# A change to a kernel

A Trainium2 kernel in Tile. Each change is traced through the code before it is run; then its result is given, and at the end why.

## The inputs

From the reference program:

~~~python
D_MODEL = 1024
BATCH = 1
SEQ = 2048
DEPTH = 1
DN_HEADS = 8
DN_HEAD_DIM = 128
DN_WIDTH = DN_HEADS * DN_HEAD_DIM
DN_CONV = 3
DN_CHUNK = 64
HY_WIDTH = 1024
HY_CONV = 3
HY_POS_DIM = 33
HY_FILTER_HIDDEN = 64
HY_MIN_DECAY = 3.07
HY_MAX_DECAY = 15.35
NORM_EPS = 1e-6
IN_SIZES = (3 * DN_WIDTH, DN_WIDTH, 2 * DN_HEADS, 2 * DN_HEADS,
            3 * HY_WIDTH, HY_WIDTH, 2 * D_MODEL)
IN_WIDTH = 4 * DN_WIDTH + 4 * DN_HEADS + 4 * HY_WIDTH + 2 * D_MODEL
kernel_name = "hybrid_gdn_hyena_parallel_encoder"
_drawn_inputs = setup_inputs
def setup_inputs(seed: int = 0) -> dict:
    key = jax.random.key(seed)
    ks = jax.random.split(key, 24)
    f32 = jnp.float32
    nrm = lambda k, shape, scale: jax.random.normal(k, shape, f32) * scale
    Dp = DEPTH
    x = jax.random.normal(ks[0], (BATCH, SEQ, D_MODEL), f32)
    norm_in_w = 1.0 + nrm(ks[1], (Dp, D_MODEL), 0.02)
    w_in = nrm(ks[2], (Dp, D_MODEL, IN_WIDTH), D_MODEL ** -0.5)
    dn_conv_w = nrm(ks[3], (Dp, DN_CONV, 3 * DN_WIDTH), DN_CONV ** -0.5)
    dn_a_log = jnp.log(jax.random.uniform(ks[4], (Dp, 2, DN_HEADS), f32, 1.0, 16.0))
    dt = jnp.exp(jax.random.uniform(ks[5], (Dp, 2, DN_HEADS), f32, math.log(1e-3), math.log(1e-1)))
    dn_dt_bias = dt + jnp.log(-jnp.expm1(-dt))
    dn_norm_w = 1.0 + nrm(ks[6], (Dp, DN_HEAD_DIM), 0.02)
    hy_conv_w = nrm(ks[7], (Dp, HY_CONV, 3 * HY_WIDTH), HY_CONV ** -0.5)
    hy_w1 = nrm(ks[8], (Dp, HY_POS_DIM, HY_FILTER_HIDDEN), HY_POS_DIM ** -0.5)
    hy_b1 = nrm(ks[9], (Dp, HY_FILTER_HIDDEN), 0.02)
    hy_w2 = nrm(ks[10], (Dp, HY_FILTER_HIDDEN, HY_FILTER_HIDDEN), HY_FILTER_HIDDEN ** -0.5)
    hy_b2 = nrm(ks[11], (Dp, HY_FILTER_HIDDEN), 0.02)
    hy_w3 = nrm(ks[12], (Dp, HY_FILTER_HIDDEN, 2 * HY_WIDTH), 0.1 * HY_FILTER_HIDDEN ** -0.5)
    hy_freq = 1.0 + nrm(ks[13], (Dp, HY_FILTER_HIDDEN), 0.02)
    base_decay = jnp.log(jnp.linspace(HY_MIN_DECAY, HY_MAX_DECAY, HY_WIDTH, dtype=f32))
    hy_log_decay = jnp.tile(base_decay, 2)[None, :] + nrm(ks[14], (Dp, 2 * HY_WIDTH), 0.05)
    hy_bias = nrm(ks[15], (Dp, HY_WIDTH), 0.1)
    w_dn_out = nrm(ks[16], (Dp, DN_WIDTH, D_MODEL), DN_WIDTH ** -0.5)
    w_hy_out = nrm(ks[17], (Dp, HY_WIDTH, D_MODEL), HY_WIDTH ** -0.5)
    w_out = nrm(ks[18], (Dp, D_MODEL, D_MODEL), D_MODEL ** -0.5)
    norm_out_w = 1.0 + nrm(ks[19], (D_MODEL,), 0.02)
    return {"x": x, "norm_in_w": norm_in_w, "w_in": w_in, "dn_conv_w": dn_conv_w,
            "dn_a_log": dn_a_log, "dn_dt_bias": dn_dt_bias, "dn_norm_w": dn_norm_w,
            "hy_conv_w": hy_conv_w, "hy_w1": hy_w1, "hy_b1": hy_b1, "hy_w2": hy_w2,
            "hy_b2": hy_b2, "hy_w3": hy_w3, "hy_freq": hy_freq, "hy_log_decay": hy_log_decay,
            "hy_bias": hy_bias, "w_dn_out": w_dn_out, "w_hy_out": w_hy_out, "w_out": w_out,
            "norm_out_w": norm_out_w}
def setup_inputs(seed=0):
    import zlib
    import numpy as np
    out = dict(_drawn_inputs(seed))
    spreads = {}
    factors = {'norm_in_w': 3.9,
     'dn_norm_w': 64.0,
     'hy_b1': 7.012,
     'hy_b2': 6.454,
     'hy_freq': 8.0,
     'norm_out_w': 8.045,
     'dn_a_log': 3.807,
     'dn_dt_bias': 2.7}
    for name, (base, spread) in spreads.items():
        noise = np.random.default_rng([zlib.crc32(name.encode()), seed]).standard_normal(out[name].shape)
        drawn = base * np.exp(spread * noise) if base else spread * noise
        out[name] = __import__('jax').numpy.asarray(drawn.astype(out[name].dtype))
    for name, factor in factors.items():
        out[name] = (out[name] * factor).astype(out[name].dtype)
    return out
~~~

## The kernel

This version passes the check below. Parts that the changes do not touch are left out, as marked.

~~~python
import math
from contextlib import ExitStack
from functools import partial
import numpy as np
import concourse.bacc as _bacc
import concourse.bass as bass
import concourse.tile as _tile
from concourse import mybir
from concourse.bass_utils import run_bass_kernel_spmd as _run
F32 = mybir.dt.float32
F32R = mybir.dt.float32r
AF = mybir.ActivationFunctionType
ALU = mybir.AluOpType
AX = mybir.AxisListType
PSUM = bass.MemoryType.PSUM
# ... lines 16 to 18 left out
D = 1024
H = 8
NCH = 16
EPS = 1e-6
# ... lines 23 to 25 left out
def _fft_consts():
# ... lines 27 to 29 left out
    co = np.zeros((64, 2, 32))
# ... lines 31 to 138 left out
class K:
# ... lines 140 to 142 left out
        self.later = []
# ... lines 144 to 161 left out
    def split(self, h, l, src, eng_h=None, eng_l=None):
        nc = self.nc
        if eng_h == "act":
            nc.scalar.activation(h, src, AF.Copy)
        else:
            (eng_h or nc.vector).tensor_copy(h, src)
        (eng_l or nc.gpsimd).tensor_tensor(l, src, h.bitcast(F32), op=ALU.subtract)
    def mm3(self, ps, ah, al, bh, bl, first=True, last=True):
        nc = self.nc
        nc.tensor.matmul(ps, lhsT=ah, rhs=bh, start=first, stop=False)
        nc.tensor.matmul(ps, lhsT=ah, rhs=bl, start=False, stop=False)
        nc.tensor.matmul(ps, lhsT=al, rhs=bh, start=False, stop=last)
# ... lines 174 to 179 left out
        self.ident = t[:, 3]
        self.eps = pool.tile([128, 1], F32, name="eps")
        nc.vector.memset(self.eps, EPS)
    def sin(self, pool, y):
        nc = self.nc
        P, N = y.shape
        k = pool.tile([P, N], F32, name="rk", tag=f"rk{P}")
# ... lines 187 to 196 left out
    def filt_hidden(self, pp, hd_dram, zeros):
        nc, tc, A = self.nc, self.tc, self.A
        N = 256
        with tc.tile_pool(name="fh", bufs=1, side="right") as cp:
# ... lines 201 to 217 left out
            for ck in range(L * 2 // N + 1):
# ... lines 219 to 229 left out
                if prev is not None:
# ... lines 231 to 237 left out
                    for d in range(2):
                        ps_, cs = slice(64 * d, 64 * d + 64), slice(32 * d, 32 * d + 32)
# ... lines 240 to 247 left out
    def filt_taps(self, pp, hd_dram, rk_dram):
        nc, tc, A = self.nc, self.tc, self.A
        N = 256
        with tc.tile_pool(name="ft", bufs=1, side="right") as cp:
# ... lines 252 to 259 left out
            for i in range(4 * 32 + 1):
                if i < 4 * 32:
                    c, p = i // 32, i % 32
                    cs = slice(N * c, N * c + N)
# ... lines 264 to 291 left out
                if prev is not None:
                    qp, qcs, qh, ql = prev
                    pk = pp.tile([128, N], F32, name="pk", tag="fb")
# ... lines 295 to 301 left out
    def filt_freq(self, pp, rk_dram, kf_dram):
        nc, tc, A = self.nc, self.tc, self.A
        rk = rk_dram.rearrange("a (b s) c -> (a b) s c", s=32)
        N = 256
        with tc.tile_pool(name="kf", bufs=4, side="right") as cp:
            prev = None
            for i in range(4 * 32 + 1):
                if i < 4 * 32:
                    s, c = i // 4, i % 4
                    cs = slice(N * c, N * c + N)
# ... lines 312 to 321 left out
                if prev is not None:
                    qs, qcs, qm, qh, ql = prev
                    pk = pp.tile([128, N], F32, name="pk", tag="fa" if i % 2 else "fb")
# ... lines 325 to 331 left out
    def conv_freq(self, pp, ru_dram, kf_dram, r2_dram):
        nc, tc, A = self.nc, self.tc, self.A
        sl = lambda t: t.rearrange("a (b s) c -> (a b) s c", s=32)
        ru, r2 = sl(ru_dram), sl(r2_dram)
        lo, hi = HALF
        N = 512
        per = D // N
        with tc.tile_pool(name="cf", bufs=1) as cp:
            T = lambda n, dt, b: cp.tile([128, N], dt, name=n, bufs=b)
            ms, st = {}, {}
            def fetch(i):
                s, c = i // per, i % per
                cs = slice(N * c, N * c + N)
# ... lines 345 to 363 left out
            def spectrum(i):
                s, c = i // per, i % per
                cs = slice(N * c, N * c + N)
# ... lines 367 to 379 left out
                (nc.vector if i % 3 == 0 else nc.gpsimd).tensor_tensor(y, y, y2, op=ALU.add)
                yh, yl = self.slot(29 + i % 3)
                self.split(yh, yl, y, eng_h="act", eng_l=nc.vector)
# ... lines 383 to 386 left out
                ev = T("ev", F32, 2)
                nc.scalar.activation(ev, pi, AF.Copy)
                self.store(r2[:, s, cs], ev)
# ... lines 390 to 394 left out
            for i in range(n + 4):
                if i + 2 < n:
                    fetch(i + 2)
                if i < n:
                    gs.append(spectrum(i))
# ... lines 400 to 406 left out
    def conv_back(self, pp, r2_dram, xz_dram, yg_dram, cbs):
        nc, tc, A = self.nc, self.tc, self.A
        with tc.tile_pool(name="cb", bufs=2) as cp:
# ... lines 410 to 431 left out
                ps = pp.tile([128, 8, 64], F32, name="py", tag=("fa", "fb")[i % 2])
# ... lines 433 to 440 left out
    def prep_h(self, xp, pp, nw, q):
# ... lines 442 to 444 left out
        S = [128, 4, 256]
        x = []
        for i in range(2):
            t = xp.tile(S, F32, name=f"x{i}", bufs=2)
            self.load(t, A["xt"][:, 4 * i:4 * i + 4, ts_])
            x.append(t)
        yield
        sq = xp.tile(S, F32, name="sq")
        nc.scalar.activation(sq, x[0], AF.Square)
        s2 = xp.tile(S, F32, name="s2")
        nc.vector.tensor_tensor(s2, x[1], x[1], op=ALU.mult)
        sq = [sq, s2]
        if q >= 2:
            nc.gpsimd.tensor_tensor(sq[0], sq[0], sq[1], op=ALU.add)
            sq = sq[:1]
        ps = pp.tile([128, 256], F32, name="ss")
        for i, t in enumerate(sq):
            for k in range(4):
                nc.tensor.matmul(ps, lhsT=self.ones, rhs=t[:, k], start=i + k == 0, stop=(i, k) == (len(sq) - 1, 3))
        rb = xp.tile([128, 256], F32, name="rb", bufs=2)
        nc.scalar.activation(rb, ps, AF.Sqrt, scale=1.0 / D, bias=self.eps)
        nc.vector.reciprocal(rb, rb)
        for i in range(2):
# ... lines 468 to 471 left out
            eng = dict(eng_h="act", eng_l=nc.vector if i else nc.gpsimd)
            if q < 4:
                self.split(*[t[q // 2][:, ks, os_] for t in self.big], hf, **eng)
            else:
                for k in range(4):
                    self.split(*[t[q // 2][4 * i + k][:, os_] for t in (self.hh, self.hl)], hf[:, k], **eng)
    def start(self, sz_dram, consts):
        tc, A = self.tc, self.A
        with tc.tile_pool(name="x", bufs=1, side="right") as xp, tc.tile_pool(name="xw", bufs=4, side="right") as wp, \
                tc.tile_pool(name="xpp", bufs=2, space=PSUM) as pp, tc.tile_pool(name="xpj", bufs=4, space=PSUM) as pj:
# ... lines 482 to 489 left out
            for h in range(1, 4):
                w.append(self.load_w(wp, A["wb"][24 + h]))
# ... lines 492 to 507 left out
    def z_out(self, pool, h, q, ps, sz_dram):
        nc = self.nc
        r = pool.tile([128, 512], F32, name="th", bufs=3)
        nc.scalar.activation(r, ps, AF.Tanh, scale=0.5)
        nc.vector.scalar_tensor_tensor(r, r, 1.0, ps, op0=ALU.add, op1=ALU.mult)
        nc.vector.tensor_scalar(r, r, self.dnw, None, op0=ALU.mult)
        self.store(sz_dram[h, :, 512 * q:512 * q + 512], r)
    def load_w(self, wp, src):
        wh = wp.tile([128, 8, 128], F32R, name="wh")
        wl = wp.tile([128, 8, 128], F32R, name="wl")
        for i in range(2):
            ks = slice(4 * i, 4 * i + 4)
            raw = wp.tile([128, 4, 128], F32, name="wraw", bufs=1)
            self.load(raw, src[:, ks])
            self.split(wh[:, ks], wl[:, ks], raw)
        return wh, wl
    def proj(self, pp, w, q):
        ps = pp.tile([128, 512], F32, name="pj")
        self.products(ps, w, q)
        if len(self.later) > self.lag:
            self.later.pop(0)()
        return ps
    def products(self, ps, w, q, ts_=slice(0, 512)):
        for k in range(8):
            for j, (a, b) in enumerate(((w[0], self.hh[q]), (w[0], self.hl[q]), (w[1], self.hh[q]))):
                self.nc.tensor.matmul(ps, lhsT=a[:, k], rhs=b[k][:, ts_], start=k == 0 and j == 0, stop=k == 7 and j == 2)
                self.tick()
    def conv_in(self, pool, tag, prev, ps, q, cw, out):
        nc = self.nc
        p = pool.tile([128, 514], F32, name=f"{tag}_p", tag=f"{tag}_p", bufs=2)
        nc.scalar.activation(p[:, 1:513], ps, AF.Copy)
        nc.scalar.activation(out, ps, AF.Copy, scale=cw[:, 1:2])
# ... lines 540 to 547 left out
    def conv_out(self, p, cw, out):
        nc = self.nc
        nc.vector.scalar_tensor_tensor(out, p[:, 0:512], cw[:, 0:1], out, op0=ALU.mult, op1=ALU.add)
        nc.vector.scalar_tensor_tensor(out, p[:, 2:514], cw[:, 2:3], out, op0=ALU.mult, op1=ALU.add)
    def quarters(self, wp, pp, pool, src, cw, tag, done, w=None):
# ... lines 553 to 564 left out
    def hyena_in(self, wp, pp, tp, ru_dram, xz_dram):
        nc, tc, A = self.nc, self.tc, self.A
        cw = self.chy
        with tc.tile_pool(name="hy", bufs=1) as hp:
# ... lines 569 to 572 left out
            self.split(*fau, fa)
            for cb in range(8):
# ... lines 575 to 585 left out
                for q in range(4):
                    cur = []
                    for j in range(2):
                        ps = self.proj(pp, pair[j], q)
                        o = hp.tile([128, 512], F32, name=f"o{j}", bufs=2)
                        cur.append((self.conv_in(hp, f"h{j}", prev and prev[j][0], ps, q, cws[j], o), o))
# ... lines 592 to 598 left out
                def turn(u, ut, g):
                    pt = tp.tile([128, 4, 128], F32, name="pt")
                    for j in range(4):
                        nc.tensor.transpose(pt[:, j], u[:, 128 * (4 * g + j):128 * (4 * g + j) + 128], self.ident)
                    ut[g] = [hp.tile([128, 4, 128], F32R, name=f"ut{n}", bufs=2) for n in "hl"]
                    self.split(*ut[g], pt, eng_h="act", eng_l=nc.vector)
                def first(ut, cb, g, p):
                    pt = tp.tile([128, 4, 128], F32, name="pt")
                    self.mm3(pt, fau[0][:, p], fau[1][:, p], *ut[g])
                    ev = hp.tile([128, 4, 128], F32, name="ev", bufs=2)
                    nc.scalar.activation(ev, pt, AF.Copy)
                    self.store(ru_dram[8 * g + p:8 * g + 8:2, :, 128 * cb:128 * cb + 128].rearrange("a p c -> p a c"), ev)
                self.later += [lambda: None, partial(turn, u, ut, 0)]
                for g in range(4):
                    if g < 3:
                        self.later.append(partial(turn, u, ut, g + 1))
                    self.later += [partial(first, ut, cb, g, 0), partial(first, ut, cb, g, 1)]
# ... lines 616 to 622 left out
                for q in range(4):
# ... lines 624 to 628 left out
                    nc.scalar.activation(sz, ps, AF.Tanh, scale=0.5)
                    nc.vector.scalar_tensor_tensor(sz, sz, 1.0, ps, op0=ALU.add, op1=ALU.mult)
# ... lines 631 to 634 left out
            while self.later:
                self.later.pop(0)()
    def gates_in(self, pp, tp, cr_dram):
        nc, tc, A = self.nc, self.tc, self.A
        with tc.tile_pool(name="ba", bufs=2, side="right") as dp:
            raw = dp.tile([128, 8, 32], F32, name="baw", bufs=1)
            self.load(raw, A["wba"])
            wb = dp.tile([128, 8, 2, 32], F32R, name="wba", bufs=1)
            self.split(wb[:, :, 0], wb[:, :, 1], raw)
            i2 = dp.tile([64, 32], F32, name="i2", bufs=1)
            nc.vector.tensor_tensor(i2, self.ident[:64, :32], self.ident[:64, 32:64], op=ALU.add)
            pba = tp.tile([128, NCH, 32], F32, name="pba", tag="pt")
            for q in range(4):
# ... lines 648 to 653 left out
                bt = dp.tile([64, 512], F32, name="bt")
                nc.scalar.activation(bt, ps, AF.Copy)
                for j in range(4):
                    nc.tensor.matmul(pba[:, 4 * q + j], lhsT=bt[:, 128 * j:128 * j + 128], rhs=i2, start=True, stop=True)
            self.gates_small(dp, pba)
            mid = dp.tile([128, 2, 128], F32, name="mid", bufs=1)
            self.load(mid, A["mid"])
            ps = tp.tile([128, 2, H, NCH], F32, name="pcum", tag="pt")
            for d in range(2):
                nc.tensor.matmul(ps[:, d], lhsT=mid[:, d], rhs=self.g[:, :, 8 * d:8 * d + 8].rearrange("p c h -> p h c"), start=True, stop=True)
            nc.scalar.activation(self.cum, ps, AF.Copy)
            pt = tp.tile([128, 2, 128], F32, name="pcr", tag="pt")
            for d in range(2):
                nc.tensor.transpose(pt[:, d], self.cum[:, d].rearrange("p h c -> p (h c)"), self.ident)
            cr = dp.tile([128, 2, 128], F32, name="cr", bufs=1)
            nc.scalar.activation(cr, pt, AF.Copy)
            self.store(cr_dram.rearrange("d r t -> r d t"), cr)
    def delta_in(self, wp, pp, tp, kvq, sqd, sz_dram, ready):
        nc, tc, A = self.nc, self.tc, self.A
        cw = self.cdn
        self.lag = 1
        with tc.tile_pool(name="di", bufs=2) as dp:
            def sums(h, r, sh, sl, q):
                ps = tp.tile([1, 512], F32, name="pss", tag="pt")
                nc.tensor.matmul(ps, lhsT=self.onesr, rhs=sh, start=True, stop=False)
                nc.tensor.matmul(ps, lhsT=self.onesr, rhs=sl, start=False, stop=True)
# ... lines 680 to 691 stand in the diff
            def put(h, w, q, t):
                self.store(kvq[h][4 * q:4 * q + 4, :, w].rearrange("c p t -> p c t"), t)
            def done(h, j, q, o):
                r = dp.tile([128, 512], F32, name="th", bufs=3)
                nc.scalar.activation(r, o, AF.Tanh)
                nc.vector.scalar_tensor_tensor(r, r, 1.0, o, op0=ALU.add, op1=ALU.mult)
                if j == 2:
                    self.later.append(partial(turn, h, r, q))
                    return
                put(h, (2, 0)[j], q, r.rearrange("p (c t) -> p c t", c=4))
                if j == 0:
                    nc.gpsimd.tensor_tensor(r, r, r, op=ALU.mult)
                    sh = dp.tile([128, 512], F32R, name="sh", bufs=1)
                    sl = dp.tile([128, 512], F32R, name="sl", tag="sq", bufs=1)
# ... lines 706 to 712 stand in the diff
            self.gran = 4
            for h in range(4, 8):
                w = self.load_w(wp, A["wb"][24 + h])
                for q in range(4):
                    self.z_out(dp, h, q, self.proj(pp, w, q), sz_dram)
            while self.later:
                self.later.pop(0)()
        self.lag = 0
    def gate_out(self, wp, pp, dp, gt_dram, bs):
        nc, A = self.nc, self.A
        w = [self.load_w(wp, A["wb"][64 + b]) for b in bs]
        for q in range(4):
            for b, wb in zip(bs, w):
                ps = self.proj(pp, wb, q)
                th = dp.tile([128, 512], F32, name="th")
                nc.scalar.activation(th, ps, AF.Tanh, scale=0.5)
                self.store(gt_dram[b, :, 512 * q:512 * q + 512], th)
                yield
    def gates_small(self, dp, pba):
        nc, A = self.nc, self.A
        V = nc.vector
        S = [128, NCH, 16]
        def tmp(n):
            return dp.tile(S, F32, name=n, bufs=1)
# ... lines 737 to 739 left out
        nc.scalar.activation(e, e, AF.Exp, scale=-1.0)
        V.tensor_scalar(r, e, 1.0, None, op0=ALU.add)
        V.reciprocal(r, r)
# ... lines 743 to 745 left out
        al = dp.tile([128, 16], F32, name="al", bufs=1)
        self.load(al, A["alog"].broadcast_to([128, 16]))
        db = dp.tile([128, 16], F32, name="db", bufs=1)
        self.load(db, A["dtb"].broadcast_to([128, 16]))
        nc.scalar.activation(al, al, AF.Exp)
        bc = lambda t: t.rearrange("p (a b) -> p a b", a=1).broadcast_to(S)
        V.tensor_tensor(y, pba[:, :, 16:32], bc(db), op=ALU.add)
        nc.scalar.activation(e, y, AF.Abs)
        nc.scalar.activation(e, e, AF.Exp, scale=-1.0)
        V.tensor_scalar(r, e, 2.0, None, op0=ALU.add)
        V.reciprocal(r, r)
        V.tensor_tensor(r, e, r, op=ALU.mult)
        V.tensor_tensor(e, r, r, op=ALU.mult)
        V.tensor_scalar(m, e, 2.0 / 19, 2.0 / 17, op0=ALU.mult, op1=ALU.add)
        for n in (15, 13, 11, 9, 7, 5, 3, 1):
            V.tensor_tensor(m, m, e, op=ALU.mult)
            V.tensor_scalar(m, m, 2.0 / n, None, op0=ALU.add)
        V.tensor_tensor(m, m, r, op=ALU.mult)
        V.tensor_scalar(y, y, 0.0, None, op0=ALU.max)
        V.tensor_tensor(y, y, m, op=ALU.add)
# ... lines 766 to 777 left out
        self.load(self.dnw, A["dnw"])
        nc.vector.tensor_scalar(self.dnw, self.dnw, 0.5, None, op0=ALU.mult)
    def delta_scalars(self, pool):
        S = [128, NCH, 16]
        self.mhalf = pool.tile([128, 4], F32, name="mhalf")
        self.nc.vector.memset(self.mhalf, -0.5)
# ... lines 784 to 790 stand in the diff
        self.load(self.msr, self.A["masks"][:, 0:2])
    def corr(self, P, pp, h, kvq, dg, c32, c64, ep, cr):
        nc = self.nc
        S4 = [128, 4, 128]
        blk = lambda b: slice(32 * b, 32 * b + 32)
        def fetch(g):
            r = []
            for n, i in (("ka", 0), ("qa", 2)):
                t = P.tile(S4, F32, name=n)
                self.load(t, kvq[h][4 * g:4 * g + 4, :, i].rearrange("c p t -> p c t"))
# ... lines 801 to 816 stand in the diff
                es = [decay(0, d) for d in range(2)]
                yield from self.wait(36)
            for r, n in enumerate("ab"):
                t = pp.tile(S4, F32, name="pk" + n, tag="f" + n)
                for j in range(4):
# ... lines 822 to 841 stand in the diff
                    nc.scalar.activation(od[blk(b)], o[blk(b), :, blk(b)], AF.Copy)
                self.store(dg[d, cs].rearrange("c b j i -> (b j) c i"), od)
                for u, v in PAIRS[d]:
                    self.store(c32[blk(u), cs, blk(v)], o[blk(u), :, blk(v)])
                self.store(c64[HALF[d], cs, HALF[1 - d]], o[HALF[d], :, HALF[1 - d]])
                sg = 1 - 2 * d
                nc.gpsimd.affine_select(e, e, pattern=[[0, 4], [sg, 128]], compare_op=ALU.is_ge, fill=0.0,
                                        base=0, channel_multiplier=-sg)
                nc.vector.tensor_tensor(e, pk[1], e, op=ALU.mult)
                self.store(ep[d, cs, :, 1].rearrange("c p i -> p c i"), e)
                if g < 3:
                    es[d] = decay(g + 1, d)
                yield from self.wait(28 if d else 12)
    def invert32(self, P, dg, nf, tf):
# ... lines 856 to 864 left out
        for j in range(1, 31):
            n = 31 - j
            t = P.tile([128, 240], F32, name="tm")
            tv = t[:, :n * j].rearrange("p (a b) -> p a b", b=j)
            nc.vector.tensor_tensor(tv, x[:, j + 1:, j:j + 1].broadcast_to([128, n, j]),
                                    x[:, j:j + 1, :j].broadcast_to([128, n, j]), op=ALU.mult)
            nc.vector.tensor_tensor(x[:, j + 1:, :j], x[:, j + 1:, :j], tv, op=ALU.add)
# ... lines 872 to 885 left out
    def invert(self, P, pp, Z, nf, tf, c32, c64, ep):
# ... lines 887 to 890 left out
        G, ptw, T = Z
        for g in range(4):
            cs = slice(4 * g, 4 * g + 4)
            Ca, Cb = [P.tile([128, 4, 128], F32, name=n) for n in ("Ca", "Cb")]
            Dm, Em, Sm = [P.tile([128, 4, 32], F32, name=n) for n in ("Dm", "Em", "Sm")]
            self.load(Ca, c32[:, cs])
            self.load(Cb, c64[:, cs])
            for t, f in ((Dm, tf), (Em, nf[1]), (Sm, nf[0])):
                self.load(t, f[cs].rearrange("c b r s -> (b r) c s"))
# ... lines 900 to 903 left out
            for s, t in pairs:
                nc.scalar.activation(ptw[blk(t), :, blk(s)], ps[blk(t)], AF.Copy)
            for b, m in enumerate((Sm, Em, Em, Sm)):
                self.evac(G[blk(b), :, blk(b)], m[blk(b)])
            for b, m in enumerate((Em, Sm, Sm, Em)):
                self.evac(T[blk(b), :, blk(b % 2)], m[blk(b)])
# ... lines 910 to 913 left out
            for b, t, v in ((0, G, 1), (3, G, 2), (1, T, 0), (2, T, 1)):
# ... lines 915 to 917 left out
            for c in range(4):
                nc.tensor.transpose(ps[:, c], G[:, c], self.ident)
# ... lines 920 to 929 left out
            for c in range(4):
                nc.tensor.matmul(ps[:, c], lhsT=p2w[:, c], rhs=T[:, c], start=True, stop=True)
            X = P.tile([128, 4, 64], F32, name="X")
            self.evac(X, ps)
            for d in range(2):
                a, b = HALF[d], HALF[1 - d]
                o = ep[d, cs, :, 0].rearrange("c p i -> p c i")
                self.store(o[a, :, a], G[a, :, a])
                self.store(o[a, :, b], X[a])
                self.store(o[b, :, b], T[b])
            yield from self.wait(6)
    def delta_prep(self, pp, kvq, dg, c32, c64, ep, nf, tf, cr, ready):
        nc = self.nc
        with self.tc.tile_pool(name="co", bufs=1, side="right") as P:
            Z = [P.tile([128, 4, 128], F32, name=n) for n in ("G", "ptw")]
            Z.append(P.tile([128, 4, 64], F32, name="T"))
# ... lines 946 to 948 left out
            def head(h):
                a, b = h % 2, h % n
                yield from self.corr(P, pp, h, kvq, dg[a], c32[b], c64[b], ep[h], cr)
                free.append(h)
# ... lines 953 to 955 left out
            while h < H or gs:
                if h < H and h in ready and h - 1 in free:
                    gs.append(head(h))
                    h += 1
                gs = [g for g in gs if next(g, 1) is None]
                yield
    def chain(self, P, pp, kvq, ep, sqd, sz_dram, og_dram):
        nc = self.nc
# ... lines 964 to 972 stand in the diff
            for m, o in ((self.mi[d], self.eg), (self.msr[:, d], self.es), (self.ones, self.gt)):
                ps = pp.tile([128, NCH, 8], F32, name="cs", tag="tr")
                nc.tensor.matmul(ps, lhsT=m, rhs=g[:, :, ds_], start=True, stop=True)
                nc.scalar.activation(o[:, :, ds_], ps, AF.Exp)
        ops, kts = {}, {}
        at = lambda n, d: (n // NCH, n % NCH if d == 0 else NCH - 1 - n % NCH)
# ... lines 979 to 998 stand in the diff
            self.load(sc, sqd[h, 512 * g:512 * g + 512].rearrange("(c p) -> p c", p=128))
            nc.vector.tensor_scalar(sc, sc, EPS, 128.0 * EPS, op0=ALU.add, op1=ALU.mult)
            nc.vector.scalar_tensor_tensor(sc, msq, 1.0 / 128.0, sc, op0=ALU.mult, op1=ALU.add)
            nc.gpsimd.tensor_tensor(sc, sc, self.mhalf[:, :4], op=ALU.pow)
            z = P.tile([128, 512], F32, name="z")
            self.load(z, sz_dram[h, :, 512 * g:512 * g + 512])
            yield
            for j in range(4):
                nc.scalar.activation(o[:, j], o[:, j], AF.Copy, scale=sc[:, j:j + 1])
            yield
            ps = pp.tile([128, 4, 128], F32, name="tr", tag="tr")
            for j in range(4):
                nc.tensor.transpose(ps[:, j], o[:, j], self.ident)
            og = P.tile([128, 512], F32, name="og")
            nc.vector.tensor_tensor(og, ps.rearrange("p a b -> p (a b)"), z, op=ALU.mult)
            self.store(og_dram[h, :, 512 * g:512 * g + 512], og)
            yield
# ... lines 1016 to 1022 stand in the diff
                St, O, M = [None, None], {}, {}
            if n + 2 < N:
                fetch(n + 2)
            info = []
            for d in range(2):
                c = at(n, d)[1]
                ci = slice(8 * d + h, 8 * d + h + 1)
                k, vr, q, e, p = ops.pop((n, d))
                ps = pp.tile([128, 3, 128], F32, name=f"ch{d}")
                po = pp.tile([128, 2, 128], F32, name="po", bufs=3)
                info.append((c, ci, k, vr, q, e, p, ps, po))
# ... lines 1034 to 1043 left out
                    nc.tensor.matmul(po[:, 0], lhsT=q, rhs=St[d], start=True, stop=True)
            yield
            for d, (c, ci, k, vr, q, e, p, ps, po) in enumerate(info):
                nc.tensor.matmul(ps[:, 1], lhsT=e, rhs=R[d], start=True, stop=True)
                Y[d] = P.tile([128, 128], F32, name=f"Y{d}", bufs=2)
                if d:
# ... lines 1050 to 1057 stand in the diff
                if s < NCH - 1:
                    nc.tensor.matmul(ps[:, 2], lhsT=kt, rhs=Y[d], start=True, stop=True)
                    Sn = P.tile([128, 128], F32, name=f"S{d}", bufs=2)
                    if s:
                        nc.vector.scalar_tensor_tensor(Sn, St[d], self.gt[:, c, ci], ps[:, 2], op0=ALU.mult, op1=ALU.add)
                    else:
                        nc.vector.tensor_copy(Sn, ps[:, 2])
                    St[d] = Sn
            for d, (c, ci, k, vr, q, e, p, ps, po) in enumerate(info):
# ... lines 1067 to 1072 left out
                if s < 8:
                    nc.scalar.activation(o, po[:, 1], AF.Copy)
                else:
                    nc.vector.tensor_tensor(o, po[:, 1], o, op=ALU.add)
                if s:
                    nc.vector.scalar_tensor_tensor(o, po[:, 0], self.eg[:, c, ci], o, op0=ALU.mult, op1=ALU.add)
                if s >= 8:
                    jk = P.tile([128, 128], F32, name="jk")
                    nc.scalar.activation(jk, o, AF.Square, accum_out=M[g][:, j:j + 1])
# ... lines 1082 to 1092 left out
    def evac(self, o, i):
        self.ne = getattr(self, "ne", 0) + 1
        if self.ne % 2:
            self.nc.scalar.activation(o, i, AF.Copy)
# ... lines 1097 to 1100 left out
    def out_w(self, wp, src, i, bufs=1):
        r = [self.slot(i), self.slot(i + 1)]
        for c in range(2):
            raw = wp.tile([128, 512], F32, name="oraw", bufs=bufs)
            self.load(raw, src[:, 512 * c:512 * c + 512])
            self.split(*r[c], raw, eng_h="act")
        return lambda part, k: r[k // 4][part][:, 128 * (k % 4):128 * (k % 4) + 128], r
    def row(self, rp, src, cb, ts_, h, l, bufs=2, tag="rf"):
        f = rp.tile([128, ts_.stop - ts_.start], F32, name=tag, bufs=bufs)
        self.load(f, src[cb, :, ts_])
        self.split(h, l, f, eng_h="act", eng_l=self.nc.vector if cb % 2 else self.nc.gpsimd)
        return h, l
    def dn_rows(self, rp, og_dram, j, cb, bufs=2):
        q = (1, 2, 0, 3)[j]
        return self.row(rp, og_dram, cb, slice(512 * q, 512 * q + 512), *self.slot(16 + (8 * j + cb) % 10), bufs)
    def dn_out(self, w, r, dp, pp, og_dram, yd_dram, after):
        nc = self.nc
        for j in range(4):
            q = (1, 2, 0, 3)[j]
            ts_ = slice(512 * q, 512 * q + 512)
            r = r or [self.dn_rows(dp, og_dram, j, cb, 4) for cb in range(8)]
            for b in range(8):
# ... lines 1123 to 1127 left out
                yd = dp.tile([128, 512], F32, name="yd", bufs=2)
                nc.scalar.activation(yd, ps, AF.Copy)
# ... lines 1130 to 1133 left out
    def hy_out(self, r, weights, pp, yg_dram, gt_dram, yd_dram):
        nc, tc, A = self.nc, self.tc, self.A
        N = 256
        with tc.tile_pool(name="rh", bufs=2) as rp:
# ... lines 1138 to 1143 left out
            self.load(nw, A["nout"].broadcast_to([128, D]))
            def last(t, mh, ml):
# ... lines 1146 to 1149 left out
                sq = rp.tile([128, 2], F32, name="sq")
                for c in range(2):
                    cs = slice(512 * c, 512 * c + 512)
# ... lines 1153 to 1155 left out
                    nc.vector.scalar_tensor_tensor(x[:, cs], ps, 0.5, x[:, cs], op0=ALU.mult, op1=ALU.add)
                    nc.scalar.activation(ps, x[:, cs], AF.Square, accum_out=sq[:, c:c + 1])
                r = rp.tile([128, 1], F32, name="r")
                nc.vector.tensor_tensor(r, sq[:, 0:1], sq[:, 1:2], op=ALU.add)
                nc.scalar.activation(r, r, AF.Sqrt, scale=1.0 / D, bias=self.eps)
                nc.vector.reciprocal(r, r)
# ... lines 1162 to 1164 left out
            for e in range(L // N + 1):
                if e < L // N:
# ... lines 1167 to 1170 left out
                    for b in range(8):
# ... lines 1172 to 1176 left out
                        nc.vector.scalar_tensor_tensor(ex, gt[:, 0], 1.0, ex, op0=ALU.add, op1=ALU.mult)
# ... lines 1178 to 1181 left out
                        nc.vector.scalar_tensor_tensor(t, t, 1.0, ps, op0=ALU.add, op1=ALU.mult)
                        nc.gpsimd.tensor_tensor(t, t, ex, op=ALU.add)
                        self.split(mh[:, b], ml[:, b], t, eng_h="act", eng_l=nc.vector)
# ... lines 1185 to 1190 left out
    def run(self):
        nc, tc, A = self.nc, self.tc, self.A
        with tc.tile_pool(name="dr", bufs=1, space=DRAM) as dr, tc.tile_pool(name="c", bufs=1) as cp:
            T = lambda n, *s: dr.tile(list(s), F32, name=n)
            ru, rk, r2 = T("ru", 32, 128, D), T("rk", 32, 128, D), T("r2", 32, 128, D)
            xz, yg, og, sz = T("xz", 8, 128, L), T("yg", 8, 128, L), T("og", 8, 128, L), T("sz", 8, 128, L)
            yd, hd, gt, kf = T("yd", 8, 128, L), T("hd", 128, 4096), T("gt", 16, 128, L), T("kf", 32, 128, D)
# ... lines 1198 to 1204 stand in the diff
            zeros = [(t[:, 4 * g:4 * g + 4], slice(0, 128), 128) for t in c32 + c64 for g in range(4)]
            zeros += [(ep[h][d, 4 * g:4 * g + 4, HALF[1 - d], 0, HALF[d]].rearrange("c p i -> p c i"), HALF[1 - d], 64)
                      for h in range(H) for d in range(2) for g in range(4)]
            def consts():
                self.consts(cp, None)
                self.small_inputs(cp)
# ... lines 1211 to 1214 left out
            with tc.tile_pool(name="hT", bufs=1) as hp, ExitStack() as right:
                rpool = lambda **k: right.enter_context(tc.tile_pool(bufs=1, side="right", **rt, **k))
# ... lines 1217 to 1221 left out
                with tc.tile_pool(name="w", bufs=2, **rt) as wp:
                    with tc.tile_pool(name="pj", bufs=3, space=PSUM, **rt) as pp:
                        with tc.tile_pool(name="tp", bufs=1, space=PSUM, **rt) as tp:
                            with tc.tile_pool(name="fp1", bufs=2, space=PSUM, **rt) as fp:
                                def filter1():
                                    yield from self.filt_hidden(fp, hd, zeros)
                                    yield from self.filt_taps(fp, hd, rk)
                                    yield from self.filt_freq(fp, rk, kf)
                                self.filler = pace(filter1(), 3, 4)
                                self.hyena_in(wp, pp, tp, ru, xz)
                                self.drain()
                            self.delta_scalars(rpool(name="sc"))
                            self.gates_in(pp, tp, cr)
                            with tc.tile_pool(name="fp2", bufs=1, space=PSUM, **rt) as fp, tc.manual_schedule(engines=PE):
                                ready = set()
                                prep = self.delta_prep(fp, kvq, dg, c32, c64, ep, nf, tf, cr, ready)
                                self.filler = prep
                                self.delta_in(wp, pp, tp, kvq, sqd, sz, ready.add)
                                b = 0
                                with tc.tile_pool(name="go", bufs=2, **rt) as gp:
# ... lines 1242 to 1247 left out
                    with tc.tile_pool(name="ch", bufs=1, side="right", **rt) as P, tc.tile_pool(name="go2", bufs=2, **rt) as gp, \
                            tc.tile_pool(name="chp", bufs=1, space=PSUM, **rt) as cps, \
                            tc.tile_pool(name="pj2", bufs=2, space=PSUM, **rt) as pp, tc.manual_schedule(engines=PE):
                        self.filler = self.chain(P, cps, kvq, ep, sqd, sz, og)
                        self.gran = ((16 - b) * 96 - 10) / (3 * H * NCH)
# ... lines 1253 to 1263 left out
                        r.append(self.dn_rows(stg, og, 0, 7))
                dp = rpool(name="dg")
                with tc.tile_pool(name="opj", bufs=3, space=PSUM, **rt) as pp, \
                        tc.tile_pool(name="ofp", bufs=2, space=PSUM, **rt) as fp, tc.manual_schedule(engines=PE):
# ... lines 1268 to 1271 left out
                    def conv():
                        yield from self.conv_freq(fp, ru, kf, r2)
                        self.gran = 4
                        for i in self.conv_back(fp, r2, xz, yg, range(8)):
# ... lines 1276 to 1278 left out
                            if i is not None and i % 4 == 2 and i >= 6:
                                assert i < 22 or self.last_quarter
                                first.append(self.row(dp, yg, i // 4 - 1, slice(0, 256), *r0(i // 4 - 1), tag="r0"))
                            yield
                        self.split(*r0(7), self.y[:, :256], eng_h="act", eng_l=nc.vector)
                        first.append(r0(7))
# ... lines 1285 to 1295 left out
                    self.dn_out(w, r, dp, pp, og, yd, after)
# ... lines 1297 to 1300 left out
                with tc.tile_pool(name="opj2", bufs=4, space=PSUM, **rt) as pp:
# ... lines 1302 to 1312 left out
~~~

## The check

Each version is built for the chip and then run in the instruction-level simulator with its race detector on. The run must end, and the outputs must be finite and agree with the reference within bounds. A version can fail by a data race, a semaphore race, a deadlock, NaN or inf, wrong values, a read of memory that it has not written, or a refusal by the build. The simulator fills memory that was never written with NaN and refuses most reads of bytes that still belong to an earlier tile. Tile gives a tile its slot at its first write; tiles of one tag take their slots in the order in which the code first writes them, while other ready work may be reordered; a deadlock over slots is found when the kernel is built. The race detector takes semaphore waits and drains, with what follows from them, as order. Queue order serves between TensorE's matmuls and transposes, except in the row-tile case below; on another engine it does not order a compute instruction's write after an earlier compute instruction's read, whatever the distance. It also counts as data races, when nothing orders them, two engines on one PSUM bank and 32-partition quadrant, reads included; two matmuls from different row tiles of one tiling mode into one bank and quadrant; and two Pool instructions in which different Q7 cores both read or both write the same 16 partitions, the cores being counted from each operand's start partition. A wait on an engine's compute instruction covers its earlier compute instructions. Most reads of SBUF or PSUM bytes last written under another tensor's name are refused, padding included.

## Change 1, to the kernel above

~~~diff
--- before.py
+++ after.py
@@ -680,12 +680,34 @@
                 row = r[0:1]
                 nc.scalar.activation(row, ps, AF.Copy)
                 self.store(sqd[h:h + 1, 512 * q:512 * q + 512], row)
-            def turn(h, r, q):
-                ps = tp.tile([128, 4, 128], F32, name="tv", tag="pt")
+            def across(r, name):
+                ps = tp.tile([128, 4, 128], F32, name=name, tag="pt")
                 for j in range(4):
                     nc.tensor.transpose(ps[:, j], r[:, 128 * j:128 * j + 128], self.ident)
-                v = dp.tile([128, 4, 128], F32, name="sq", bufs=1)
-                nc.vector.tensor_copy(v, ps)
+                return ps, dp.tile([128, 4, 128], F32, name="sq", bufs=1)
+            def turn_k(h, r, q):
+                ps, t = across(r, "tk")
+                nc.vector.tensor_copy(t, ps)
+                put(h, 3, q, t)
+                if q == 0:
+                    self.ss = dp.tile([128, NCH], F32, name="ss")
+                ss = self.ss
+                for j in range(4):
+                    nc.scalar.activation(ps[:, j], ps[:, j], AF.Square, accum_out=ss[:, 4 * q + j:4 * q + j + 1])
+                if q == 3:
+                    kn = self.kn[:, h]
+                    nc.vector.tensor_scalar(ss, ss, EPS, None, op0=ALU.add)
+                    nc.gpsimd.tensor_tensor(kn, ss, self.half, op=ALU.pow)
+                    rk = dp.tile([128, NCH], F32, name="rk", bufs=1)
+                    nc.vector.reciprocal(rk, ss)
+                    for d in range(2):
+                        an = self.an[:, :, 8 * d + h]
+                        nc.vector.scalar_tensor_tensor(an, an, -1.0, rk, op0=ALU.mult, op1=ALU.mult)
+            def turn(h, r, q):
+                ps, v = across(r, "tv")
+                for j in range(4):
+                    c = 4 * q + j
+                    nc.scalar.activation(v[:, j], ps[:, j], AF.Copy, scale=self.kn[:, h, c:c + 1])
                 put(h, 1, q, v)
                 if q == 3:
                     ready(h)
@@ -706,7 +728,7 @@
                     self.split(sh, sl, r, eng_l=nc.vector)
                     self.later.append(partial(sums, h, r, sh, sl, q))
                 else:
-                    self.later.append(lambda: None)
+                    self.later.append(partial(turn_k, h, r, q))
             for h in range(H):
                 for j in (1, 0, 2):
                     self.quarters(wp, pp, dp, A["wb"][8 * j + h], cw[:, 8 * j + h], "d", partial(done, h, j))
@@ -784,7 +806,9 @@
         self.beta = self.an = pool.tile(S, F32, name="beta")
         self.g = pool.tile(S, F32, name="g")
         self.cum = pool.tile([128, 2, H, NCH], F32, name="cum")
-        self.ss = pool.tile([128, H, NCH], F32, name="ss")
+        self.half = pool.tile([128, NCH], F32, name="half")
+        self.nc.vector.memset(self.half, 0.5)
+        self.kn = pool.tile([128, H, NCH], F32, name="kn")
         self.onesr = pool.tile([128, 1], F32R, name="onesr")
         self.nc.vector.tensor_copy(self.onesr, self.ones[:, 0:1])
         self.msr = pool.tile([128, 2, 128], F32, name="msr")
@@ -801,16 +825,18 @@
                 r.append(t)
             return r
         def decay(g, d):
-            e = P.tile(S4, F32, name="e", bufs=3)
+            e = P.tile(S4, F32, name="e", bufs=2)
             rows = cr[d, NCH * h + 4 * g:NCH * h + 4 * g + 4].rearrange("(a c) t -> a (c t)", a=1)
             self.load(e.rearrange("p c t -> p (c t)"), rows.broadcast_to([128, 512]))
             for j in range(4):
                 nc.scalar.activation(e[:, j], e[:, j], AF.Relu, scale=-1.0, bias=self.cum[:, d, h, 4 * g + j:4 * g + j + 1])
             nc.scalar.activation(e, e, AF.Exp, scale=-1.0)
-            return e
+            o = P.tile(S4, F32, name="co", bufs=2)
+            an = self.an[:, 4 * g:4 * g + 4, 8 * d + h:8 * d + h + 1]
+            nc.gpsimd.tensor_tensor(o, e, an.broadcast_to(S4), op=ALU.mult)
+            return e, o
         for g in range(4):
             cs = slice(4 * g, 4 * g + 4)
-            col = lambda t, d: t[:, cs, 8 * d + h:8 * d + h + 1].broadcast_to(S4)
             pk = []
             if g == 0:
                 kq = fetch(0)
@@ -822,20 +848,8 @@
                     nc.tensor.matmul(t[:, j], lhsT=kq[0][:, j], rhs=kq[r][:, j], start=True, stop=True)
                 pk.append(t)
             kq = fetch(g + 1) if g < 3 else None
-            ss = self.ss[:, h, cs]
-            for j in range(4):
-                jk = P.tile([128, 128], F32, name="jk")
-                nc.vector.scalar_tensor_tensor(jk, pk[0][:, j], 1.0, self.ident, op0=ALU.mult, op1=ALU.mult, accum_out=ss[:, j:j + 1])
-            nc.vector.tensor_scalar(ss, ss, EPS, None, op0=ALU.add)
-            rk = P.tile([128, 4], F32, name="rk")
-            nc.vector.reciprocal(rk, ss)
             for d in range(2):
-                an = self.an[:, cs, 8 * d + h]
-                nc.vector.scalar_tensor_tensor(an, an, -1.0, rk, op0=ALU.mult, op1=ALU.mult)
-            for d in range(2):
-                e = es[d]
-                o = P.tile(S4, F32, name="co")
-                nc.gpsimd.tensor_tensor(o, e, col(self.an, d), op=ALU.mult)
+                e, o = es[d]
                 nc.vector.tensor_tensor(o, pk[0], o, op=ALU.mult)
                 od = P.tile([128, 4, 32], F32, name="od")
                 for b in range(4):
@@ -964,9 +978,6 @@
         N = H * NCH
         for n in ("eg", "gt", "es"):
             setattr(self, n, P.tile([128, NCH, 16], F32, name=n))
-        self.kn = P.tile([128, H, NCH], F32, name="kn")
-        nc.gpsimd.memset(self.kn, 0.5)
-        nc.gpsimd.tensor_tensor(self.kn, self.ss, self.kn, op=ALU.pow)
         g = self.g
         for d in range(2):
             ds_ = slice(8 * d, 8 * d + 8)
@@ -979,20 +990,13 @@
         def fetch(n):
             for d in range(2):
                 h, c = at(n, d)
-                a = P.tile([128, 3, 128], F32, name=f"kvq{d}", bufs=3)
+                a = P.tile([128, 4, 128], F32, name=f"kvq{d}", bufs=3)
                 self.load(a, kvq[h][c])
                 b = P.tile([128, 2, 128], F32, name=f"ep{d}", bufs=3)
                 self.load(b, ep[h][d, c])
-                nc.gpsimd.tensor_scalar(a[:, 1], a[:, 1], self.kn[:, h, c:c + 1], None, op0=ALU.mult)
+                nc.scalar.activation(a[:, 3], a[:, 3], AF.Copy, scale=self.es[:, c, 8 * d + h:8 * d + h + 1])
+                kts[n, d] = a[:, 3]
                 ops[n, d] = (a[:, 0], a[:, 1], a[:, 2], b[:, 0], b[:, 1])
-        def turn(n):
-            ps = pp.tile([128, 2, 128], F32, name="tk", tag="tr")
-            for d in range(2):
-                nc.tensor.transpose(ps[:, d], ops[n, d][0], self.ident)
-            for d in range(2):
-                h, c = at(n, d)
-                kts[n, d] = P.tile([128, 128], F32, name=f"kt{d}", bufs=2)
-                nc.scalar.activation(kts[n, d], ps[:, d], AF.Copy, scale=self.es[:, c, 8 * d + h:8 * d + h + 1])
         def finish(h, g, o, msq):
             cs = slice(4 * g, 4 * g + 4)
             sc = P.tile([128, 4], F32, name="sc", bufs=2)
@@ -1016,7 +1020,6 @@
         fin = iter(())
         fetch(0)
         fetch(1)
-        turn(0)
         for n in range(N):
             h, s = n // NCH, n % NCH
             if s == 0:
@@ -1050,8 +1053,6 @@
                     nc.scalar.activation(Y[d], ps[:, 1], AF.Copy, scale=self.an[:, c, ci])
                 else:
                     nc.vector.tensor_scalar(Y[d], ps[:, 1], self.an[:, c, ci], None, op0=ALU.mult)
-            if n + 1 < N:
-                turn(n + 1)
             yield
             for d, (c, ci, k, vr, q, e, p, ps, po) in enumerate(info):
                 kt = kts.pop((n, d))
@@ -1198,7 +1199,7 @@
             dg = [T(f"dg{i}", 2, NCH, 4, 32, 32) for i in range(2)]
             nf, tf = [T(f"nf{i}", 2, NCH, 4, 32, 32) for i in range(2)], [T(f"tf{i}", NCH, 4, 32, 32) for i in range(2)]
             c32, c64 = [[T(f"c{n}_{i}", 128, NCH, 128) for i in range(3)] for n in (32, 64)]
-            kvq = [T(f"kvq{h}", NCH, 128, 3, 128) for h in range(H)]
+            kvq = [T(f"kvq{h}", NCH, 128, 4, 128) for h in range(H)]
             ep = [T(f"ep{h}", 2, NCH, 128, 2, 128) for h in range(H)]
             sqd = T("sqd", H, L)
             cr = T("cr", 2, H * NCH, 128)
~~~

### Trace

1. Hunks, in the diff's order.
 - `delta_in`: new `across` (PSUM tile of tag `pt`, SBUF tile `sq`, bufs=1). New `turn_k` writes `kvq` index 3, `self.ss`, `self.kn[:, h]` and `self.an`. `turn` now scales v by `kn`.
 - `done`: for j=1 the queued `lambda: None` becomes `partial(turn_k, h, r, q)`.
 - `delta_scalars`: `self.ss` goes; `self.half` [128,16] and `self.kn` [128,8,16] come.
 - `corr`: `e` bufs 3 to 2; `decay` also makes `co`, bufs 2; the diagonal sums, `rk` and the `an` update go.
 - `chain`: `kn` and its pow go; `kvq{d}` tiles grow to 4 blocks; the scaling of block 1 and `turn(n)` go; block 3 is scaled in place.
 - `run`: `kvq` DRAM grows to [16,128,4,128].

2. Values of `turn_k`. Transposing k gives [position, channel], so `Square` with `accum_out` sums over channels per position. That equals the diagonal of `pk[0]`, which the old code extracted. The four calls q=0..3 write columns 0-3, 4-7, 8-11 and 12-15 of `ss`, and q==3 reads all 16. `kn = (ss+EPS)**0.5` and `an = -an/ss` match the removed formulas. Nothing is read unwritten.

3. Operands of `turn_k`. The in-place `Square` on `ps` is ScalarE reading and writing fp32 PSUM, which the Trainium skill's page "PSUM — Partial Sum Buffer" allows. The Pool pow reads only SBUF (`ss`, `half`). `half` is set by the memset in `delta_scalars`, which `run` calls before `delta_in`. Legal throughout.

4. Order of `kn` and `an` against readers. Heads run `for j in (1, 0, 2)`, and `later` is first in, first out, so `turn_k(h, ·, 3)` is traced before `turn(h, ·, 0)`, which reads `kn`. `ready(h)` comes in `turn` at q==3, so `corr` and its `decay` are traced after `an` is final. Tile's tracked dependencies therefore order both.

5. `corr` slots. At g=0 two `e` and two `co` are live, filling both tags. In trip d=0 the last use of `o` is the `c64` store, and of `e` the `ep` store. Only then does `es[d] = decay(g + 1, d)` ask for a third of each, so it takes the d=0 slot. At g=3 no further `decay` is made. Heads do not overlap here: `head(h)` needs `h - 1 in free`, which is appended after `corr`. No cycle. Space: `e` loses 2048 bytes per partition, `co` gains 2048, `jk` and `rk` go.

6. `chain`. `at(n, d)` selects the same head and chunk for load and scale. Block 3 is [position, channel], the layout that the removed transpose produced, and `es` has been filled by the `Exp` loop before `fetch(0)`. v arrives already multiplied by `kn`. `corr` reads only indices 0 and 2, so the scaled v disturbs nothing there. `kts` is popped at step n after being set at step n-2; the tile has bufs=3. Steps n, n+1 and n+2 fit. Size per partition: +3072 for `kvq{d}`, -2048 for `kt{d}`, -512 for `kn`, net +512; the pool total cannot be formed from the printed lines.

7. Slots in `delta_in`. Is tag `sq`, one slot, still safe? Its users are `sl = dp.tile(..., tag="sq", bufs=1)`, the v tile, and now the k tile `t`. Tag `pt` is also one slot: `tc.tile_pool(name="tp", bufs=1, space=PSUM)`, and its users are `pss` in `sums`, `tv` and now `tk`. So these are two single-slot resources, and their acquisition order matters.

8. When does a queued closure run? In `proj`: `if len(self.later) > self.lag: self.later.pop(0)()`, with `self.lag = 1`. A pop needs at least two entries and leaves at least one. Hence after the first push the queue never empties through `proj`, and the newest entry always stays until another is pushed.

9. Run head 0. The k stage pushes K0, K1, K2, K3 (`turn_k`, q=0..3). Whatever the exact point at which `quarters` calls `done` (its body is left out), by step 8 K3 is still queued when the q stage first calls `done(0, 0, 0, o)`. That call at once does `self.split(sh, sl, r, eng_l=nc.vector)`, the first write of sl0, and pushes S0 (`sums`). The queue ends K3, S0. The next pop that reaches them takes K3 first, then S0.

10. Trace order from there: sl0 is written (takes the `sq` slot); K3's transposes write `tk` (takes the `pt` slot); K3's `nc.vector.tensor_copy(t, ps)` is the first write of `t`, tag `sq`; then S0's matmuls are the first writes of `pss`, tag `pt`.
 - The `sq` slot frees only when sl0's last reader is done: `matmul(ps, lhsT=self.onesr, rhs=sl, ...)` in S0.
 - That matmul writes `pss`, which needs the `pt` slot, held by `tk`.
 - `tk` frees only after its readers, among them `tensor_copy(t, ps)`, which needs the `sq` slot.
 So `t` waits for S0, S0 waits for `tk`, and `tk` waits for `t`. This closes on itself.

11. Can reordering escape it? `t` cannot take `sq` before sl0, since tiles of one tag are first written in code order and sl0's write is earlier. `pss` likewise cannot precede `tk` in tag `pt`. No other slot exists in either tag.

12. Why the old version avoided it: K0..K3 were `lambda: None`, so the entry always stuck ahead of S0 held no slots. The older v turns T0..T3 sit four empty entries ahead of S0. On a schedule where `done` for quarter q-1 follows `proj` q, and the last two come after `proj` 3, the queue before S0 is only the last empty entry, with T3 gone. Between S0 and T0, S3 precedes T0 in the queue, so sl3 is released first. An sl1 written while S0 is queued waits for S0 but holds no `pt`, so that wait resolves. The replaced empty closure was thus the spacing.

13. One limit: lines of `quarters` are left out. Only an extra drain of `later` inside it would break step 8; the printed pops are in `proj` and in the closing `while self.later`.

14. Weighing. Values, operand rules, DRAM layout and the `corr` and `chain` slots hold in the printed lines. The cycle between `sq` and `pt` is present at the first head on every schedule, so it is met first and does not depend on timing. Slot deadlocks are found while the kernel is built. The forecast is that the build reports a deadlock.

Verdict before the run: it deadlocks (chance of passing: 6 in 100).

### Result

The version deadlocked.

~~~text
DeadlockException: Deadlock detected!
Tile ka_13035 (needed by I-13036, InstDMACopy from kernel.py::146) is waiting for a slot of tag 'ka' (without tag= or offset=, a tile's tag is its name) of pool 'co' (bufs=1); all of that tag's slots are held by ka_12920.
Tile e_13052 (needed by I-13053, InstDMACopy from kernel.py::146) is waiting for a slot of tag 'e' (without tag= or offset=, a tile's tag is its name) of pool 'co' (bufs=2); all of that tag's slots are held by e_12924, e_12933.
Tile sq_12495 (needed by I-12496, InstTensorCopy from kernel.py::690) is waiting for a slot of tag 'sq' (without tag= or offset=, a tile's tag is its name) of pool 'di' (bufs=1); all of that tag's slots are held by sl_12462.
Tile pss_12550 (needed by I-12551, InstMatmult from kernel.py::678) is waiting for a slot of tag 'pt' of pool 'tp' (bufs=1); all of that tag's slots are held by tk_12490.
Tile qa_13037 (needed by I-13038, InstDMACopy from kernel.py::146) is waiting for a slot of tag 'qa' (without tag= or offset=, a tile's tag is its name) of pool 'co' (bufs=1); all of that tag's slots are held by qa_12922.
Tile sh_12521 (needed by I-12523, InstTensorCopy from kernel.py::167) is waiting for a slot of tag 'sh' (without tag= or offset=, a tile's tag is its name) of pool 'di' (bufs=1); all of that tag's slots are held by sh_12461.
Tile th_12575 (needed by I-12576, InstActivation from kernel.py::718) is waiting for a slot of tag 'th' (without tag= or offset=, a tile's tag is its name) of pool 'di' (bufs=3); all of that tag's slots are held by th_12456, th_12516, th_12564.
Tile wraw_12996 (needed by I-12997, InstDMACopy from kernel.py::146) is waiting for a slot of tag 'wraw' (without tag= or offset=, a tile's tag is its name) of pool 'w' (bufs=1); all of that tag's slots are held by wraw_12992.
[cut]
~~~

## Trying a fix

Step 10 found this fault. `sq_12495` is the `t` of K3's `turn_k` and waits for `sl_12462`; S0's `pss_12550` waits for `tk_12490`. A repair can spare `turn_k` the `sq` slot. The tile `r`, kept for the transposes, can take their result without more space.

~~~diff
--- before.py
+++ after.py
@@ -685,7 +685,8 @@
                 for j in range(4):
                     nc.tensor.transpose(ps[:, j], r[:, 128 * j:128 * j + 128], self.ident)
-                return ps, dp.tile([128, 4, 128], F32, name="sq", bufs=1)
+                return ps
             def turn_k(h, r, q):
-                ps, t = across(r, "tk")
+                ps = across(r, "tk")
+                t = r.rearrange("p (c t) -> p c t", c=4)
                 nc.vector.tensor_copy(t, ps)
                 put(h, 3, q, t)
@@ -705,5 +706,6 @@
                         nc.vector.scalar_tensor_tensor(an, an, -1.0, rk, op0=ALU.mult, op1=ALU.mult)
             def turn(h, r, q):
-                ps, v = across(r, "tv")
+                ps = across(r, "tv")
+                v = dp.tile([128, 4, 128], F32, name="sq", bufs=1)
                 for j in range(4):
                     c = 4 * q + j
~~~

`tk` now needs no further slot before it is released, so S0 can take `pt` and release `sl`. The copy overwrites `r` only after the four transposes and the store to index 0, which Tile orders. K1, K2 and K3 hold three `th` slots, but the likely schedule of `quarters` pops K1 and K2 before the next `th`. T0 still follows S3 in `sq`. The main risk is the unverified space of `chain`, 512 bytes larger. Chance of passing: 77 in 100.

The patched version passed the check.

The pass confirms that without a `sq` slot for `turn_k` the build finds no deadlock, and that `chain` with its 512 more bytes fits. It does not prove the pop order in `quarters`, which the forecast calls likely from left-out lines, and the patched version was not run on a chip. The patch cures the fault. It keeps the whole change, but each copy waits for the index 0 store and holds its `th` slot through the index 3 store. A separate tag for `t` would be another place, at 2048 bytes per partition.

## Why change 1 failed

The deciding rule is the check's: tiles of one tag are first written in code order, and a deadlock over slots is found when the kernel is built. In the passing kernel `self.later.append(lambda: None)` took neither slot between the write of `sl` and `sums`, so the one-slot tags `sq` and `pt` could not wait for each other there.

On a chip. The build stops while the instructions are being ordered, so no program exists and nothing reaches a chip.

The trace in hindsight. Step 10 decided it, with the single slots of step 7 and the entry left behind in steps 8 and 9. Recounted, the net 512 bytes of step 6 hold (3072 - 2048 - 512), and the patched version shows that the pool total, which that step could not form, fits.

Steps 8, 9 and 13 rested on the left-out body of `quarters`; the failing build agrees with the order they assume. That the cycle falls at the first head, as step 14 says, is likely: the message names no head.

No second fault showed.

To carry over. When an empty entry in a queue of deferred closures is given real work, list each tag it takes whose slots can all be held at that point against tiles that later entries' owners have already written before being queued, and follow the waits for a cycle.
